# A change to a kernel

A Trainium2 kernel in raw Bass. Each change is traced through the code before it is run; then its result is given, and at the end why.

## The inputs

From the reference program:

~~~python
D_MODEL = 1024
BATCH = 1
SEQ = 128
DEPTH = 2
DEC_BATCH = 1
DEC_SEQ = 256
PAST_LEN = 128
GRID_W = 64
N_EVEN = (DEPTH + 1) // 2
N_ODD = DEPTH // 2
EPS = 1e-6
Q_BLOCK = 128
ROPE_THETA = 10000.0
SSD_HEADS = 16
SSD_HEADDIM = 64
SSD_INNER = SSD_HEADS * SSD_HEADDIM
SSD_GROUPS = 2
SSD_STATE = 64
SSD_CONV = 3
SSD_CHUNK = 128
SSD_CONV_DIM = SSD_INNER + 2 * SSD_GROUPS * SSD_STATE
MLA_HEADS = 8
MLA_Q_LORA = 256
MLA_KV_LORA = 128
MLA_NOPE = 64
MLA_ROPE = 32
MLA_V = 64
MLA_QK = MLA_NOPE + MLA_ROPE
EVEN_SPLITS = (SSD_INNER,
               SSD_INNER + SSD_CONV_DIM,
               SSD_INNER + SSD_CONV_DIM + SSD_HEADS,
               SSD_INNER + SSD_CONV_DIM + SSD_HEADS + MLA_Q_LORA)
E_IN = EVEN_SPLITS[-1] + MLA_KV_LORA + MLA_ROPE
E_OUT = SSD_INNER + MLA_HEADS * MLA_V
GQA_HEADS = 16
GQA_KV_HEADS = 4
GQA_HEAD_DIM = 64
ODD_SPLITS = (GQA_HEADS * GQA_HEAD_DIM, (GQA_HEADS + GQA_KV_HEADS) * GQA_HEAD_DIM)
O_OUT = GQA_HEADS * GQA_HEAD_DIM
TOP_K = 2
~~~

## The kernel

This version passes the check below. Parts that the changes do not touch are left out, as marked.

~~~python
import math
from contextlib import ExitStack
import numpy as np
import concourse.bass as bass
from concourse import mybir
P = 128
D = 1024
DC = D // P
T = 384
NT = T // P
DEPTH = 2
EPS = 1e-6
HS, PS, NS = 16, 64, 64
HG = HS // 2
HM, NOPE, ROPE, VM = 8, 64, 32, 64
QM = NOPE + ROPE
HQ, HKV, HD = 16, 4, 64
NE, NG, GS, FE = 16, 4, 4, 256
# ... lines 19 to 21 left out
SLOT = 3072
RING = 8
# ... lines 24 to 31 left out
S_MOE1 = S_OUTO + N_OUTO
N_SLOTS = S_MOE1 + N_MOE
BIG = 1e30
SMALL = [("ident", P), ("ones", P), ("tri_f", P), ("tri_b", P), ("mask_f", P), ("mask_b", P),
         ("cos_e", 2 * ROPE), ("sin_e", 2 * ROPE), ("cos_o", 2 * HD), ("sin_o", 2 * HD),
         ("g_mix", DEPTH * DC), ("g_ffn", DEPTH * DC), ("b_ada", DEPTH * 48), ("conv_w", 3 * CONV_C), ("conv_b", CONV_C),
# ... lines 38 to 44 stand in the diff
    OFF[_n] = (_at, _w)
    _at += _w
N_SMALL = _at
def build(nc, small_d, x_d, w_d, y_d, stf_d, stb_d, ckv_d, kpe_d, gk_d, gv_d):
    f32 = mybir.dt.float32
    ALU = mybir.AluOpType
    ACT = mybir.ActivationFunctionType
    AX = mybir.AxisListType
    MUL, ADD, SUB, MAX, MIN, EQ = ALU.mult, ALU.add, ALU.subtract, ALU.max, ALU.min, ALU.is_equal
    ctx = ExitStack()
    with ctx:
        sb = lambda name, n: ctx.enter_context(nc.sbuf_tensor(name, [P, n], f32))
        sem = lambda name: ctx.enter_context(nc.semaphore(name))
        ring = ctx.enter_context(nc.sbuf_tensor("ring", [P, RING, SLOT], f32))
        xT = ctx.enter_context(nc.sbuf_tensor("xT", [P, DC, T], f32))
# ... lines 60 to 66 stand in the diff
        def sm(name):
            o, w = OFF[name]
            return small[:, o:o + w]
        ident, ones = sm("ident"), sm("ones")
        tri = [sm("tri_f"), sm("tri_b")]
        mask = [sm("mask_f"), sm("mask_b")]
        def region(base, *widths):
            out, at = [], base
            for w in widths:
                out.append(U[:, at:at + w])
                at += w
            assert at <= U_SIZE, at
            return out
        mod = [misc[:, 0:96], misc[:, 96:192]]
# ... lines 81 to 100 left out
        h0 = [sm("h0")[:, 0:512], sm("h0")[:, 512:1024]]
# ... lines 102 to 108 left out
        mkt, mot = region(TAIL, HM * QM, HM * VM)
        mss = e_sm[:, 864:872]
        lsq = hTt[:, 0:1152]
        lr = [mkT[:, 0:384], mkT[:, 384:768]]
        qkv, gkT, gPb, gPTb, oT, gkt, gsq, got, odd_sm = region(
            0, NT * 1536, HKV * 512, 768, 768, 3072, 512, 1024, 1024, 200)
        qkv3 = qkv.rearrange("p (t n) -> p t n", t=NT)
        gkT3 = gkT.rearrange("p (h n) -> p h n", h=HKV)
# ... lines 117 to 128 stand in the diff
            xtok_ready xtok_used xdt_ready g_ready seg_ready dec_ready s_ready diag_done xw_ready st_done
# ... lines 130 to 138 stand in the diff
            jobs.append((name, by))
        STEPS = [(2, False), (1, True), (2, True), (0, True)]
        STATES = [(1,), (0,), (), (0, 1)]
        def attention_jobs(kind, heads):
            units = [(t, h) for t in range(NT) for h in range(heads)]
            job((kind, "s", 0), "A")
            for u in range(len(units)):
                if u + 1 < len(units):
                    job((kind, "s", u + 1), "A")
                job((kind, "pT", u), "D")
# ... lines 149 to 151 left out
        for l in range(DEPTH):
# ... lines 153 to 194 left out
            else:
                for s in range(N_INO):
                    for t in range(NT):
                        job(("in", s, t), "A" if s % 2 else "D")
                for t in range(NT):
                    job(("gqT", t, 0), "A")
                    job(("gqT", t, 1), "A")
                    job(("gkT", t), "A")
                job(("gkT", 3), "A")
                attention_jobs("gqa", HQ)
            for c in range(DC):
# ... lines 206 to 213 stand in the diff
        emptied, _cnt = [], {"A": 0, "D": 0}
        for n, by in jobs:
            _cnt[by] += 1
            emptied.append((by, _cnt[by]))
        free_of = {"A": S["free_act"], "D": S["free_dve"]}
        bank = lambda j: ps[:, j % RB, :]
# ... lines 220 to 222 left out
        TILE = [slice(P * t, P * t + P) for t in range(NT)]
        SEG = [slice(0, P), slice(P, T)]
        block = ctx.enter_context(nc.Block())
        @block.sync
        def _(sp):
            def load(n, at, wait):
                if wait is not None:
                    sp.wait_ge(S["slot_used"], wait)
                sp.dma_start(ring[:, at, :], w_d[bass.ds(n, 1), :, :].rearrange("a p n -> p (a n)")).then_inc(slot_full[at], 16)
# ... lines 232 to 238 left out
            sp.wait_ge(S["x_new"], 4 * DC)
            sp.dma_start(y_d, xT[:, :, :]).then_inc(outs["y"], 16)
            for n in outs:
                sp.wait_ge(outs[n], 16)
        @block.tensor
        def _(pe):
            at = [0]
            def fill(*name):
                j = at[0]
                assert jobs[j][0] == name, (jobs[j], name)
                if j >= RB:
                    by, n = emptied[j - RB]
                    pe.wait_ge(free_of[by], n)
                at[0] += 1
                return bank(j)
            def filled(ins):
                ins.then_inc(S["job_done"], 1)
            def slot(n):
                pe.wait_ge(slot_full[n % RING], 16 * (n // RING + 1))
                return ring[:, n % RING, :]
            def used(ins):
                ins.then_inc(S["slot_used"], 1)
            mm = pe.matmul
            def ada(l, j):
# ... lines 263 to 273 left out
                if j == N_ADA - 1:
                    pe.drain().then_inc(S["ada_done"], 1)
# ... lines 276 to 327 left out
            def project_out(l, n_k, cols, first, src):
                pe.wait_ge(S["o_ready"], NT * (l + 1))
                for j, n in enumerate(cols):
                    w = slot(first + j)[:, 0:n_k * P * n].rearrange("p (k n) -> p k n", k=n_k)
                    for m in range(n):
                        b = fill("out", l, sum(cols[:j]) + m)
                        ins = project("out", b[:, 0:T], lambda k: w[:, k, P * m:P * m + P], src, n_k)
                        filled(ins)
                    pe.drain().then_inc(S["slot_used"], 1)
            def moe(l):
                sum_squares(l, 1)
                pe.wait_ge(S["h_ready"], 2 * l + 2)
                b = fill("rt", l)
                wr = sm("w_router").rearrange("p (k e) -> p k e", k=DC)
# ... lines 342 to 393 stand in the diff
            sum_squares(0, 0)
            pe.wait_ge(S["h_ready"], 1)
            wdk = sm("w_dk").rearrange("p (k n) -> p k n", k=DC)
            b = fill("dk")
            for t in range(NT):
                ins = project("dk", b[:, 48 * t:48 * t + 48], lambda k: hT[:, k, TILE[t]], lambda k: wdk[:, k, :])
            filled(ins)
            for s in range(N_INE):
                w = slot(S_INE + s).rearrange("p (k n) -> p k n", k=DC)
# ... lines 403 to 412 left out
                pe.drain().then_inc(S["slot_used"], 1)
# ... lines 414 to 423 left out
            for i, (t, full) in enumerate(STEPS):
# ... lines 425 to 432 left out
                if full:
# ... lines 434 to 444 left out
                    def diag(u):
                        q, d = u // 2, u % 2
                        pe.wait_ge(S["s_ready"], base + u + 1)
                        for h in range(4):
                            hh = 4 * (q % 2) + h
# ... lines 450 to 523 left out
            for s in range(N_INO):
# ... lines 525 to 528 left out
                pe.drain().then_inc(S["slot_used"], 1)
# ... lines 530 to 554 left out
        def _(act):
            n_chain, n_taken = [0], [0]
            mine = [j for j, (_, by) in enumerate(jobs) if by == "A"]
            def link(ins):
                n_chain[0] += 1
                ins.then_inc(S["chain_act"], 1)
                act.wait_ge(S["chain_act"], n_chain[0])
            def take(*name):
                j = mine[n_taken[0]]
                assert jobs[j][0] == name, (jobs[j], name)
                act.wait_ge(S["job_done"], j + 1)
                n_taken[0] += 1
                return bank(j)
            def emptied_by(ins):
                ins.then_inc(S["free_act"], 1)
# ... lines 570 to 576 left out
            act.dma_start(xT[:, :, :], x_d).then_inc(S["in_x"], 16)
            act.wait_ge(S["in_small"], 16)
            A(condS, sm("cond"), ACT.Silu).then_inc(S["cond_ready"], 1)
            def norm(l, i):
                if l == 0 and i == 0:
                    act.wait_ge(S["in_x"], 16)
                else:
                    act.wait_ge(S["x_new"], DC * (2 * l + i))
                A(hT, xT[:, :, :], ACT.Square).then_inc(S["sq_ready"], 1)
# ... lines 586 to 589 left out
                act.sem_inc(S["free_act"], 1)
            def attention(kind, heads, Pb, nm, rs, oT_of):
                base = 0 if kind == "mla" else NT * HM
                units = [(t, h) for t in range(NT) for h in range(heads)]
                for u, (t, h) in enumerate(units):
# ... lines 595 to 602 left out
                    act.sem_inc(S["free_act"], 1)
# ... lines 604 to 606 left out
            def turned(kind, heads, t, oT_of):
                for k in range(heads // 8):
                    b = take(kind, "oT", t, k)
                    ins = act.copy(oT_of(t, k), b[:, 0:512].rearrange("p (c t) -> p c t", c=4))
                    emptied_by(ins)
                act.wait_ge(S["free_act"], emptied[index[(kind, "oT", t, heads // 8 - 1)]][1])
                act.sem_inc(S["o_ready"], 1)
            def qk_rsqrt(n_step, ss, n, scale):
                act.wait_ge(S["qk_sq"], n_step + 1)
                rsqrt(ss, ss, n, scale).then_inc(S["qk_r"], 1)
            def moe(l):
                norm(l, 1)
                b = take("rt", l)
# ... lines 620 to 637 stand in the diff
                act.wait_ge(S["xc_raw"], c + 1)
                A(xc3[:, c, :], xc3[:, c, :], ACT.Silu, bias=convb[:, c:c + 1]).then_inc(S["xc_ready"], 1)
            act.wait_ge(S["h_ready"], 1)
            for c in range(CONV_C):
                b = take("xbc", c)
# ... lines 643 to 646 left out
                act.copy(xr[c % 2][:, 1:129], b[:, 0:P])
                act.copy(xr[c % 2][:, 130:386], b[:, P:T]).then_inc(S["xr_ready"], 1)
                act.wait_ge(S["xr_ready"], c + 1)
                act.sem_inc(S["free_act"], 1)
# ... lines 651 to 653 left out
            for i, (lo, w) in enumerate([(0, 256), (256, 384), (640, 384)]):
                for t in range(NT):
                    b = take("z", i, t)
                    A(zs3[:, t, lo:lo + w], b[:, 0:w], ACT.Silu).then_inc(S["z_ready"], 1)
                    act.wait_ge(S["z_ready"], 3 * i + t + 1)
                    act.sem_inc(S["free_act"], 1)
# ... lines 660 to 669 left out
            for i, (t, full) in enumerate(STEPS):
# ... lines 671 to 678 left out
                act.sem_inc(S["xtok_ready"], 1)
                if full:
# ... lines 681 to 684 left out
                    act.sem_inc(S["g_ready"], 1)
# ... lines 686 to 690 left out
                    rsqrt(ssd_r, ssd_r, D).then_inc(S["ynorm_ready"], 1)
# ... lines 692 to 697 left out
            for k, n in ((0, 2 * P), (1, P)):
                b = take("sl", k)
                link(A(lr[k], b[:, 0:T], ACT.Ln, bias=EPS, scale=1.0 / n))
                act.sem_inc(S["free_act"], 1)
                A(lr[k], lr[k], ACT.Exp, scale=-0.5).then_inc(S["lr_ready"], 1)
            mkt3 = mkt.rearrange("p (h n) -> p h n", h=HM)
            def turn_qk(name, i, out):
                for hh in range(2):
                    b = take(name, i, hh)
                    act.copy(out(hh), b[0:QM, :].rearrange("p (h n) -> p h n", h=4)).then_inc(S["qkT_ready"], 1)
                    act.wait_ge(S["qkT_ready"], 2 * (i + (NT if name == "kT" else 0)) + hh + 1)
                    act.sem_inc(S["free_act"], 1)
            for t in range(NT):
# ... lines 711 to 714 left out
                act.sem_inc(S["qt_copied"], 1)
                qk_rsqrt(t, mss, QM, QM ** -0.5)
                turn_qk("qT", t, lambda hh: mqT3[0:QM, 4 * hh:4 * hh + 4, TILE[t]])
            for s in range(4):
# ... lines 719 to 724 left out
                act.sem_inc(S["qt_copied"], 1)
# ... lines 726 to 730 left out
            for s in range(1, N_INO, 2):
                for t in range(NT):
# ... lines 733 to 735 left out
                    act.copy(qkv3[:, t, 384 * s:384 * s + 384], b[:, 0:384]).then_inc(S["qkv_ready"], 1)
                    act.wait_ge(S["qkv_ready"], NT * (s // 2) + t + 1)
                    act.sem_inc(S["free_act"], 1)
            n_t = [2 * (NT + 4)]
            def turn_gqa(out, *name):
                b = take(*name)
                n_t[0] += 1
                act.copy(out, b[:, :].rearrange("p (h n) -> p h n", h=4)).then_inc(S["qkT_ready"], 1)
                act.wait_ge(S["qkT_ready"], n_t[0])
                act.sem_inc(S["free_act"], 1)
# ... lines 746 to 755 left out
        def _(dve):
            n_chain, n_taken = [0], [0]
            mine = [j for j, (_, by) in enumerate(jobs) if by == "D"]
            def link(ins):
                n_chain[0] += 1
                ins.then_inc(S["chain_dve"], 1)
                dve.wait_ge(S["chain_dve"], n_chain[0])
            def take(*name):
                j = mine[n_taken[0]]
                assert jobs[j][0] == name, (jobs[j], name)
                dve.wait_ge(S["job_done"], j + 1)
                n_taken[0] += 1
                return bank(j)
            def emptied_by(ins):
                ins.then_inc(S["free_dve"], 1)
            def after(*name):
                dve.wait_ge(S["job_done"], index[name] + 1)
            tt, ts, stt = dve.tensor_tensor, dve.tensor_scalar, dve.scalar_tensor_tensor
            def spread(ap, n):
                return ap.unsqueeze(2).broadcast_to([ap.shape[0], ap.shape[1], n])
            def over(ap, n):
# ... lines 777 to 779 left out
            def modulation(l):
                dve.wait_ge(S["ada_done"], l + 1)
                b_ada = sm("b_ada")[:, 48 * l:48 * l + 48]
                tt(mod[l].rearrange("p (c n) -> p c n", n=2), ps[:, 7, 0:96].rearrange("p (c n) -> p c n", n=2),
                   spread(b_ada, 2), ADD).then_inc(S["mod_ready"], 1)
# ... lines 785 to 799 left out
            def residual(l, part, name):
                gt = mod[l][:, 16 * part:16 * part + 16]
                for c in range(DC):
                    b = take(name, l, c)
                    for s in range(2):
                        ins = stt(xT[:, c, SEG[s]], b[:, SEG[s]], gt[:, 2 * c + s:2 * c + s + 1], xT[:, c, SEG[s]], MUL, ADD)
                    ins.then_inc(S["x_new"], 1)
                    dve.wait_ge(S["x_new"], DC * (2 * l + (part == 5)) + c + 1)
                    dve.sem_inc(S["free_dve"], 1)
# ... lines 809 to 819 left out
            def qk_norm(n_step, x, nh, n, gain, ss, tmp, cos, sin, rope_at):
                link(tt(tmp, x, x, MUL))
                dve.tensor_reduce(ss, tmp, AX.X, ADD).then_inc(S["qk_sq"], 1)
# ... lines 823 to 827 left out
            def attention(kind, heads, nm, rs, Pb, PTb, ot):
# ... lines 829 to 835 left out
                for u, (t, h) in enumerate(units):
# ... lines 837 to 844 left out
                    dve.sem_inc(S["free_dve"], 1)
# ... lines 846 to 854 left out
            def gates_of(l):
                fw = sm("first_wins")
                s, sel, msel, key, oh1, ms2, oh2 = rt48[1], rt48[2], rt48[3], rt48[4], rt48[5], rt48[6], rt48[7]
# ... lines 858 to 878 left out
                pick(rt12[9], rt12[8], NG, fw[:, 0:NG], rt3[0:2])
                link(tt(msel.rearrange("p (q n) -> p q n", n=GS), v, spread(rt12[9], GS), MUL))
                link(ts(rt12[10], rt12[9], -1.0, BIG, ADD, MUL))
                link(tt(msel.rearrange("p (q n) -> p q n", n=GS), msel.rearrange("p (q n) -> p q n", n=GS), spread(rt12[10], GS), ADD))
                pick(oh1, msel, NE, fw[:, NG:], rt3[2:4])
                link(stt(ms2, oh1, -3 * BIG, msel, MUL, ADD))
                pick(oh2, ms2, NE, fw[:, NG:], rt3[4:6])
                link(tt(oh1, oh1, oh2, ADD))
                link(tt(oh1, oh1, s, MUL))
                link(dve.tensor_reduce(rt3[6], cut3(oh1), AX.X, ADD))
# ... lines 889 to 924 stand in the diff
            dve.wait_ge(S["h_ready"], 1)
            for i in range(2):
                for c in (0, 129, 386):
                    link(dve.memset(xr[i][:, c:c + 1], 0.0))
            dve.sem_inc(S["xr_used"], 1)
            b = take("dk")
            emptied_by(dve.tensor_copy(dk, b[:, 0:144]))
            dve.wait_ge(S["free_dve"], 1)
            dve.sem_inc(S["dk_copied"], 1)
            cw = sm("conv_w")
            for c in range(CONV_C):
# ... lines 936 to 939 left out
                stt(o, r[:, 2:387], cw[:, 2 * CONV_C + c:2 * CONV_C + c + 1], o, MUL, ADD).then_inc(S["xc_raw"], 1)
# ... lines 941 to 953 left out
            dve.sem_inc(S["dt_ready"], 1)
            b = take("cum")
            emptied_by(ts(e96[4], b[:, 0:96], -1.0, None, MUL))
            dve.wait_ge(S["free_dve"], emptied[index[("cum",)]][1])
# ... lines 958 to 960 left out
            dve.wait_ge(S["free_dve"], emptied[index[("tot",)]][1])
            dve.sem_inc(S["cum_copied"], 1)
# ... lines 963 to 965 left out
            for i, (t, full) in enumerate(STEPS):
                dve.wait_ge(S["xtok_ready"], i + 1)
                col = lambda d: slice(48 * d + HS * t, 48 * d + HS * t + HS)
                if full:
# ... lines 970 to 972 left out
                    def segment(u):
# ... lines 974 to 982 left out
                        dve.sem_inc(S["free_dve"], 1)
                    def scores(u):
# ... lines 985 to 988 left out
                        tt(cut(dec[d], 4), cut(dec[d], 4), over(Gs2[q // 2], 4), MUL).then_inc(S["s_ready"], 1)
# ... lines 990 to 997 left out
                    if t:
                        for d in range(2):
                            for g in range(2):
                                b = take("off", i, d, g)
                                link(tt(cut(ytmp, 8), cut(b[:, 0:512], 8), spread(e96[5][:, 48 * d + HS * t + 8 * g:48 * d + HS * t + 8 * g + 8], PS), MUL))
                                dve.sem_inc(S["free_dve"], 1)
                                link(tt(ytok[:, 512 * g:512 * g + 512], ytok[:, 512 * g:512 * g + 512], ytmp, ADD))
                    dve.wait_ge(S["z_ready"], 3 * NT)
                    tt(ytok, ytok, zs3[:, t, :], MUL).then_inc(S["ysq_ready"], 1)
                    dve.wait_ge(S["ynorm_ready"], nfull + 1)
                    ts(ytok, ytok, ssd_r[:, 0:1], None, MUL).then_inc(S["ynormed"], 1)
                    after("yT", i, 1)
                    nfull += 1
                for d in STATES[i]:
                    link(tt(cut(xw, HS), cut(xtok, HS), spread(e96[7][:, col(d)], PS), MUL))
                    dve.sem_inc(S["xw_ready"], 1)
# ... lines 1014 to 1024 left out
                    dve.sem_inc(S["free_dve"], 1)
                    dve.sem_inc(S["st_done"], 1)
                dve.sem_inc(S["xtok_used"], 1)
            tt(lsq, lat, lat, MUL).then_inc(S["lsq_ready"], 1)
# ... lines 1029 to 1035 left out
            for k in range(NT + 4):
                s = k - NT
                dve.wait_ge(S["qt_copied"], k + 1)
                if s >= 0:
                    kpe = dk3[:, s, HS:48] if s < NT else sm("kpe_cache")
# ... lines 1041 to 1045 left out
                dve.sem_inc(S["qk_ready"], 1)
# ... lines 1047 to 1051 left out
            for n in ("ckv", "kpe", "stf", "stb"):
                dve.wait_ge(outs[n], 16)
            dve.sem_inc(S["xr_used"], 1)
# ... lines 1055 to 1058 left out
            dve.wait_ge(S["free_dve"], emptied[index[("in", 2, NT - 1)]][1])
            dve.wait_ge(S["qkv_ready"], 2 * NT)
            step = NT + 4
            for t in range(NT):
                for x, nh, g in ((qkv3[:, t, 0:1024], HQ, "gq_norm"), (qkv3[:, t, 1024:1280], HKV, "gk_norm")):
# ... lines 1064 to 1070 left out
                    dve.sem_inc(S["qk_ready"], 1)
# ... lines 1072 to 1074 left out
                link(dve.tensor_copy(cut(gkt, HKV)[:, :, 64 * i:64 * i + 64], cut(sm("k_cache"), HKV)))
            dve.sem_inc(S["qk_ready"], 1)
# ... lines 1077 to 1080 left out
        def _(pool):
            pool.wait_ge(S["dk_copied"], 1)
            pool.dma_start(kpe_d, dk3[:, 0, HS:48]).then_inc(outs["kpe"], 16)
            pool.wait_ge(S["st_done"], 4)
            pool.dma_start(stf_d, h0[0]).then_inc(outs["stf"], 16)
            pool.dma_start(stb_d, h0[1]).then_inc(outs["stb"], 16)
            pool.wait_ge(S["latn_ready"], 1)
            pool.dma_start(ckv_d, latT[:, 2, 0:P]).then_inc(outs["ckv"], 16)
            pool.wait_ge(S["qk_ready"], NT + 4 + 2)
            pool.dma_start(gk_d, qkv3[:, 0, 1024:1280]).then_inc(outs["gk"], 16)
            pool.dma_start(gv_d, qkv3[:, 0, 1280:1536]).then_inc(outs["gv"], 16)
def _constants():
    f = np.float32
    j, i = np.arange(P)[:, None], np.arange(P)[None, :]
# ... lines 1095 to 1100 stand in the diff
        half = n // 4
        inv = np.power(f(THETA), -np.arange(half, dtype=f) / f(half)).astype(f)
        cos, sin = [], []
        for pos in (tok // GRID_W, tok % GRID_W):
            ang = pos.astype(f)[:, None] * inv[None, :]
            cos += [np.cos(ang)] * 2
            sin += [-np.sin(ang), np.sin(ang)]
        for kind, parts in (("cos_", cos), ("sin_", sin)):
            a = np.concatenate(parts, axis=1).astype(f)
# ... lines 1110 to 1114 left out
def _rows(v):
    return np.tile(np.asarray(v).reshape(1, -1), (P, 1))
# ... lines 1117 to 1120 left out
def kernel(**inputs):
# ... lines 1122 to 1128 left out
    c.update(g_mix=_chunks(a["g_mix"]), g_ffn=_chunks(a["g_ffn"]), b_ada=_chunks(a["b_ada"]),
# ... lines 1130 to 1137 left out
             k_cache=a["cache_gqa_k"][0, 0].reshape(P, -1), v_cache=a["cache_gqa_v"][0, 0].reshape(P, -1),
             h0=np.concatenate([state(a["state_ssd_fwd"]), state(a["state_ssd_bwd"])], axis=1),
# ... lines 1140 to 1142 left out
    slots = np.zeros((N_SLOTS, P, SLOT), w_in.dtype)
# ... lines 1144 to 1159 left out
    ins = [nc.dram_tensor(n, v.shape, mybir.dt.from_np(v.dtype), kind="ExternalInput").ap() for n, v in arrays.items()]
# ... lines 1161 to 1170 left out
~~~

## The check

Each version is built for the chip and then run in the instruction-level simulator with its race detector on. The run must end, and the outputs must be finite and agree with the reference within bounds. A version can fail by a data race, a semaphore race, a deadlock, NaN or inf, wrong values, a read of memory that it has not written, or a refusal by the build. The simulator fills memory that was never written with NaN and refuses most reads of bytes that still belong to an earlier tile. The race detector takes semaphore waits and drains, with what follows from them, as order. Queue order serves between TensorE's matmuls and transposes, except in the row-tile case below; on another engine it does not order a compute instruction's write after an earlier compute instruction's read, whatever the distance. It also counts as data races, when nothing orders them, two engines on one PSUM bank and 32-partition quadrant, reads included; two matmuls from different row tiles of one tiling mode into one bank and quadrant; and two Pool instructions in which different Q7 cores both read or both write the same 16 partitions, the cores being counted from each operand's start partition. A wait on an engine's compute instruction covers its earlier compute instructions. Most reads of SBUF or PSUM bytes last written under another tensor's name are refused, padding included.

## Change 1, to the kernel above

~~~diff
--- before.py
+++ after.py
@@ -38,7 +38,7 @@
          ("ssd_norm", DC), ("q_a_norm", 2), ("kv_a_norm", 1), ("cond", 2 * DC),
          ("q_norm", QM), ("k_norm", QM), ("gq_norm", HD), ("gk_norm", HD), ("router_bias", NE),
          ("a_log", 2 * HS), ("dt_bias", 2 * HS), ("d_skip", HS), ("first_wins", NG + NE),
-         ("ckv_cache", P), ("kpe_cache", ROPE), ("k_cache", HKV * HD), ("v_cache", HKV * HD), ("h0", 2 * HG * PS),
+         ("slots", P), ("ckv_cache", P), ("kpe_cache", ROPE), ("k_cache", HKV * HD), ("v_cache", HKV * HD), ("h0", 2 * HG * PS),
          ("w_router", DC * NE), ("w_dk", DC * 48), ("w_q_b", 2 * HM * QM), ("w_kv_b", HM * (NOPE + VM))]
 OFF, _at = {}, 0
 for _n, _w in SMALL:
@@ -60,7 +60,7 @@
         hTt = sb("hT", DC * T)
         small = sb("small", N_SMALL)
         misc = sb("misc", 256)
-        U_SIZE = 15240
+        U_SIZE = 15110
         U = sb("U", U_SIZE)
         ps = ctx.enter_context(nc.psum_tensor("ps", [P, 8, 512], f32))
         hT = hTt[:, :].rearrange("p (c t) -> p c t", c=DC)
@@ -117,12 +117,21 @@
         gqT3 = hTt[:, :].rearrange("p (h n) -> p h n", h=8)
         oT3 = oT.rearrange("p (c t) -> p c t", c=8)
         gnm, grs, gss = odd_sm[:, 0:48], odd_sm[:, 48:96], odd_sm[:, 96:112]
-        yacc, sil, act_b, actT, gcur, rt = region(0, NT * D, 512, 512, 512, NT * GS, 1600)
-        yacc3 = yacc.rearrange("p (t n) -> p t n", t=NT)
+        htok, xg, xgT, S_sb, sel, yacc, sil, act_b, actT, rt = region(
+            0, NT * D, D, NT * D, NT * T, NT * P, NT * D, 512, 512, 512, 1100)
+        htok3 = htok.rearrange("p (t n) -> p t n", t=NT)
+        xgT3 = xgT.rearrange("p (b n) -> p b n", b=NT)
+        yacc3 = yacc.rearrange("p (b n) -> p b n", b=NT)
         rt48 = [rt[:, 48 * i:48 * i + 48] for i in range(12)]
         rt12 = [rt[:, 576 + 12 * i:576 + 12 * i + 12] for i in range(12)]
         rt3 = [rt[:, 720 + 3 * i:720 + 3 * i + 3] for i in range(8)]
         gates = rt48[11]
+        posm = rt[:, 760:772]
+        gslot = rt[:, 776:776 + NT * GS]
+        gcur = rt[:, 824:824 + NT * GS]
+        pcol = rt[:, 804:807]
+        flags_f = rt[:, 808:816]
+        flags = rt[:, 816:824].bitcast(mybir.dt.int32)
         names = """in_small in_x cond_ready ada_done mod_ready sq_ready ss_used r_ready h_ready ab_ready slot_used job_done
             free_act free_dve chain_dve chain_act xr_ready xr_used xc_raw xc_ready z_ready lat_copied
             dk_copied e_in e_mid dt_ready cum_copied e_cum
@@ -130,9 +139,13 @@
             ytok_ready ysq_ready ynorm_ready ynormed yT_ready ssd_done lsq_ready lr_ready latn_ready
             qt_copied qk_sq qk_r qk_ready kt_nope qkT_ready
             max_ready p_ready pt_ready pv_done o_tok o_ready x_new
-            qkv_ready rt_exp gates_ready sil_ready act_ready tr_done trc_ready dn_done acc_ready au_done gcur_ready""".split()
+            qkv_ready rt_exp gates_ready flags_ready
+            sel_ready xg_done xg_copied gslot_ready xgT_done xgT_by_act xgT_by_dve ysum_ready sc_done sc_used gcur_ready""".split()
         S = {n: sem(n) for n in names}
         slot_full = [sem(f"slot_full{i}") for i in range(RING)]
+        steps = "au_done sil_ready act_ready tr_done trc_ready dn_done acc_ready".split()
+        MAIN = {n: sem(n) for n in steps}
+        OVER = {n: sem("over_" + n) for n in steps}
         outs = {n: sem("stored_" + n) for n in ("y", "stf", "stb", "ckv", "kpe", "gk", "gv")}
         jobs = []
         def job(name, by):
@@ -206,8 +219,9 @@
                 job(("out", l, c), "D")
             job(("ss", l, 1), "A")
             job(("rt", l), "A")
-            for c in range(DC):
-                job(("moe", l, c), "D")
+            for j in range(2 * NT):
+                job(("htok", l, j), "A")
+            job(("pos", l), "D")
         RB = 5
         index = {n: i for i, (n, _) in enumerate(jobs)}
         assert len(index) == len(jobs)
@@ -342,52 +356,110 @@
                 for t in range(NT):
                     ins = project("rt", b[:, NE * t:NE * t + NE], lambda k: hT[:, k, TILE[t]], lambda k: wr[:, k, :])
                 filled(ins)
+                for j in range(2 * NT):
+                    b = fill("htok", l, j)
+                    for c in range(4):
+                        ins = pe.transpose(b[:, P * c:P * c + P], hT[:, 4 * (j % 2) + c, TILE[j // 2]], ident)
+                    filled(ins)
+                pe.wait_ge(S["gates_ready"], l + 1)
+                b = fill("pos", l)
+                for t in range(NT):
+                    for v in range(t + 1):
+                        mm(b[:, NG * t:NG * t + NG], ones if v < t else tri[0], rt12[9][:, NG * v:NG * v + NG], start=(v == 0), stop=(v == t))
+                for v in range(NT):
+                    ins = mm(b[:, 12:16], ones, rt12[9][:, NG * v:NG * v + NG], start=(v == 0), stop=(v == NT - 1))
+                filled(ins)
                 for by in "AD":
                     pe.wait_ge(free_of[by], max([n for o, n in emptied[:at[0]] if o == by]))
                 pe.wait_ge(S["mod_ready"], 2)
-                pe.wait_ge(S["gates_ready"], l + 1)
+                pe.wait_ge(S["flags_ready"], l + 1)
                 first = S_MOE1 if l else S_MOE0
-                n_u = 4 * NT
-                tot = NG * n_u * l
                 with pe.Fori(0, NG) as g:
-                    def down(v):
-                        e, t = v // NT, v % NT
-                        a2 = (first + 2 * e + 1) % RING
-                        pe.wait_ge(S["act_ready"], g * n_u + (tot + v + 1))
-                        for j in range(2):
-                            ins = pe.transpose(ps[:, 2 + v % 2, P * j:P * j + P], act_b[:, 256 * (v % 2) + P * j:256 * (v % 2) + P * j + P], ident)
-                        ins.then_inc(S["tr_done"], 1)
-                        pe.wait_ge(S["trc_ready"], g * n_u + (tot + v + 1))
-                        if v >= 2:
-                            pe.wait_ge(S["acc_ready"], g * n_u + (tot + v - 1))
-                        for hh in range(2):
-                            for j in range(2):
-                                ins = mm(ps[:, 4 + 2 * (v % 2) + hh, :], actT[:, 256 * (v % 2) + P * j:256 * (v % 2) + P * j + P],
-                                         ring[:, a2, 1024 + 1024 * j + 512 * hh:1024 + 1024 * j + 512 * hh + 512], start=(j == 0), stop=(j == 1))
-                        ins.then_inc(S["dn_done"], 1)
-                        if t == NT - 1:
-                            pe.drain().then_inc(S["slot_used"], 2)
-                    for u in range(n_u):
-                        e, t = u // NT, u % NT
+                    def count(per_group, n):
+                        return g * per_group + (per_group * NG * l + n)
+                    def gather(b):
+                        pe.wait_ge(S["sel_ready"], count(NT, b + 1))
+                        for t in range(NT):
+                            p = sel[:, P * t:P * t + P]
+                            for h in range(2):
+                                mm(ps[:, 4 + h, :], p, htok3[:, t, 512 * h:512 * h + 512], start=(t == 0), stop=(t == NT - 1))
+                            mm(ps[:, 6, 0:GS], p, gcur[:, GS * t:GS * t + GS], start=(t == 0), stop=(t == NT - 1))
+                        for t in range(NT):
+                            ins = pe.transpose(ps[:, 3, P * t:P * t + P], sel[:, P * t:P * t + P], ident)
+                        ins.then_inc(S["xg_done"], 1)
+                        pe.wait_ge(S["xg_copied"], count(NT, b + 1))
+                        pe.wait_ge(S["gslot_ready"], count(NT, b + 1))
+                        for c in range(DC):
+                            ins = pe.transpose(ps[:, 2 + c // 4, P * (c % 4):P * (c % 4) + P], xg[:, P * c:P * c + P], ident)
+                        ins.then_inc(S["xgT_done"], 1)
+                        pe.wait_ge(S["xgT_by_act"], count(NT, b + 1))
+                        pe.wait_ge(S["xgT_by_dve"], count(NT, b + 1))
+                    def up(e, b, M, bank_, per, n):
                         a1, a2 = (first + 2 * e) % RING, (first + 2 * e + 1) % RING
-                        if t == 0:
-                            pe.wait_ge(slot_full[a1], g * 16 + 16 * ((first + 2 * e) // RING + 1))
-                            pe.wait_ge(slot_full[a2], g * 16 + 16 * ((first + 2 * e + 1) // RING + 1))
-                        if u >= 2:
-                            pe.wait_ge(S["act_ready"], g * n_u + (tot + u - 1))
                         for k in range(DC):
                             w = ring[:, a1, 512 * k:512 * k + 512] if k < 6 else ring[:, a2, 512 * (k - 6):512 * (k - 6) + 512]
-                            ins = mm(ps[:, u % 2, :], hT[:, k, TILE[t]], w, start=(k == 0), stop=(k == DC - 1))
-                        ins.then_inc(S["au_done"], 1)
-                        if u:
-                            down(u - 1)
-                    down(n_u - 1)
-                    pe.wait_ge(S["acc_ready"], g * n_u + (tot + n_u))
-                for c in range(DC):
-                    b = fill("moe", l, c)
-                    for t in range(NT):
-                        ins = pe.transpose(b[:, P * t:P * t + P], yacc3[:, t, P * c:P * c + P], ident)
-                    filled(ins)
+                            ins = mm(ps[:, bank_, :], xgT3[:, b, P * k:P * k + P], w, start=(k == 0), stop=(k == DC - 1))
+                        ins.then_inc(M["au_done"], 1)
+                    def down(e, M, at_, bank_t, bank_y, per, n):
+                        a2 = (first + 2 * e + 1) % RING
+                        pe.wait_ge(M["act_ready"], count(per, n + 1))
+                        for j in range(2):
+                            ins = pe.transpose(ps[:, bank_t, P * j:P * j + P], act_b[:, 256 * at_ + P * j:256 * at_ + P * j + P], ident)
+                        ins.then_inc(M["tr_done"], 1)
+                        pe.wait_ge(M["trc_ready"], count(per, n + 1))
+                        if n:
+                            pe.wait_ge(M["acc_ready"], count(per, n))
+                        for h in range(2):
+                            for j in range(2):
+                                ins = mm(ps[:, bank_y + h, :], actT[:, 256 * at_ + P * j:256 * at_ + P * j + P],
+                                         ring[:, a2, 1024 + 1024 * j + 512 * h:1024 + 1024 * j + 512 * h + 512], start=(j == 0), stop=(j == 1))
+                        ins.then_inc(M["dn_done"], 1)
+                    def scatter(b):
+                        pe.wait_ge(S["ysum_ready"], count(NT, b + 1))
+                        for c in range(DC):
+                            if c >= 4:
+                                pe.wait_ge(S["sc_used"], count(NT * DC, DC * b + c - 3))
+                            mm(ps[:, 4 + c % 4, 0:T], yacc3[:, b, P * c:P * c + P], S_sb[:, T * b:T * b + T],
+                               start=True, stop=True).then_inc(S["sc_done"], 1)
+                        pe.wait_ge(S["sc_used"], count(NT * DC, DC * b + DC))
+                    over = [pe.value_load(flags[0:1, bass.ds(g * 2 + b, 1)], min_val=0, max_val=1) for b in range(2)]
+                    gather(0)
+                    for b in (1, 2):
+                        with pe.If(over[b - 1]):
+                            gather(b)
+                        with pe.Else():
+                            for k in ("xg_done", "xgT_done"):
+                                pe.wait_ge(S[k], count(NT, b))
+                                pe.sem_inc(S[k], 1)
+                    for e in range(GS):
+                        for a in (first + 2 * e, first + 2 * e + 1):
+                            pe.wait_ge(slot_full[a % RING], g * 16 + 16 * (a // RING + 1))
+                        if e >= 2:
+                            pe.wait_ge(MAIN["act_ready"], count(GS, e - 1))
+                        up(e, 0, MAIN, e % 2, GS, e)
+                        if e:
+                            down(e - 1, MAIN, (e - 1) % 2, 2, 4, GS, e - 1)
+                            pe.drain().then_inc(S["slot_used"], 2)
+                        for b in (1, 2):
+                            n = 2 * e + b - 1
+                            with pe.If(over[b - 1]):
+                                up(e, b, OVER, 3, 2 * GS, n)
+                                down(e, OVER, 0, 3, 6, 2 * GS, n)
+                                pe.wait_ge(OVER["acc_ready"], count(2 * GS, n + 1))
+                            with pe.Else():
+                                for k in ("au_done", "tr_done", "dn_done"):
+                                    if n:
+                                        pe.wait_ge(OVER[k], count(2 * GS, n))
+                                    pe.sem_inc(OVER[k], 1)
+                    down(GS - 1, MAIN, (GS - 1) % 2, 2, 4, GS, GS - 1)
+                    pe.drain().then_inc(S["slot_used"], 2)
+                    scatter(0)
+                    for b in (1, 2):
+                        with pe.If(over[b - 1]):
+                            scatter(b)
+                        with pe.Else():
+                            pe.wait_ge(S["sc_done"], count(NT * DC, DC * b))
+                            pe.sem_inc(S["sc_done"], DC)
             pe.wait_ge(S["in_small"], 16)
             for j in range(N_ADA):
                 ada(0, j)
@@ -620,18 +692,49 @@
                 A(rt48[0], b[:, 0:48], ACT.Exp, scale=-1.0).then_inc(S["rt_exp"], 1)
                 act.wait_ge(S["rt_exp"], l + 1)
                 act.sem_inc(S["free_act"], 1)
-                n_u = 4 * NT
-                tot = NG * n_u * l
+                for j in range(2 * NT):
+                    b = take("htok", l, j)
+                    emptied_by(act.copy(htok3[:, j // 2, 512 * (j % 2):512 * (j % 2) + 512], b[:, :]))
+                act.wait_ge(S["flags_ready"], l + 1)
                 with act.Fori(0, NG) as g:
-                    def turned_act(v):
-                        act.wait_ge(S["tr_done"], g * n_u + (tot + v + 1))
-                        act.copy(actT[:, 256 * (v % 2):256 * (v % 2) + 256], ps[:, 2 + v % 2, 0:256]).then_inc(S["trc_ready"], 1)
-                    for u in range(n_u):
-                        act.wait_ge(S["au_done"], g * n_u + (tot + u + 1))
-                        A(sil[:, 256 * (u % 2):256 * (u % 2) + 256], ps[:, u % 2, 0:256], ACT.Silu).then_inc(S["sil_ready"], 1)
-                        if u:
-                            turned_act(u - 1)
-                    turned_act(n_u - 1)
+                    def count(per_group, n):
+                        return g * per_group + (per_group * NG * l + n)
+                    def gather(b):
+                        act.wait_ge(S["xg_done"], count(NT, b + 1))
+                        act.copy(S_sb[:, T * b:T * b + T], ps[:, 3, 0:T])
+                        act.copy(xg, ps[:, 4:6, :].rearrange("p a n -> p (a n)")).then_inc(S["xg_copied"], 1)
+                        act.wait_ge(S["xgT_done"], count(NT, b + 1))
+                        act.copy(xgT3[:, b, 512:1024], ps[:, 3, :]).then_inc(S["xgT_by_act"], 1)
+                    def silu(M, at_, bank_, per, n):
+                        act.wait_ge(M["au_done"], count(per, n + 1))
+                        A(sil[:, 256 * at_:256 * at_ + 256], ps[:, bank_, 0:256], ACT.Silu).then_inc(M["sil_ready"], 1)
+                    def turned_act(M, at_, bank_t, per, n):
+                        act.wait_ge(M["tr_done"], count(per, n + 1))
+                        act.copy(actT[:, 256 * at_:256 * at_ + 256], ps[:, bank_t, 0:256]).then_inc(M["trc_ready"], 1)
+                    over = [act.value_load(flags[0:1, bass.ds(g * 2 + b, 1)], min_val=0, max_val=1) for b in range(2)]
+                    gather(0)
+                    for b in (1, 2):
+                        with act.If(over[b - 1]):
+                            gather(b)
+                        with act.Else():
+                            for k in ("xg_copied", "xgT_by_act"):
+                                act.wait_ge(S[k], count(NT, b))
+                                act.sem_inc(S[k], 1)
+                    for e in range(GS):
+                        silu(MAIN, e % 2, e % 2, GS, e)
+                        if e:
+                            turned_act(MAIN, (e - 1) % 2, 2, GS, e - 1)
+                        for b in (1, 2):
+                            n = 2 * e + b - 1
+                            with act.If(over[b - 1]):
+                                silu(OVER, b - 1, 3, 2 * GS, n)
+                                turned_act(OVER, 0, 3, 2 * GS, n)
+                            with act.Else():
+                                for k in ("sil_ready", "trc_ready"):
+                                    if n:
+                                        act.wait_ge(OVER[k], count(2 * GS, n))
+                                    act.sem_inc(OVER[k], 1)
+                    turned_act(MAIN, (GS - 1) % 2, 2, GS, GS - 1)
             norm(0, 0)
             convb = sm("conv_b")
             def conv_silu(c):
@@ -889,36 +992,90 @@
                 link(dve.reciprocal(rt3[7], rt3[6]))
                 link(tt(cut3(gates), cut3(oh1), spread(rt3[7], NE), MUL))
                 dve.sem_inc(S["gates_ready"], 1)
+                b = take("pos", l)
+                link(tt(posm, b[:, 0:12], rt12[9], MUL))
+                for n in range(2):
+                    link(ts(flags_f.rearrange("p (g n) -> p g n", n=2)[:, :, n], b[:, 12:16], float(P * (n + 1)), None, ALU.is_gt))
+                link(dve.tensor_copy(flags, flags_f))
+                dve.sem_inc(S["free_dve"], 1)
+                dve.sem_inc(S["flags_ready"], 1)
             def moe(l):
                 norm(l, 1)
-                if l:
-                    for n in ("gk", "gv"):
-                        dve.wait_ge(outs[n], 16)
+                for n in ("gk", "gv") if l else ("ckv", "kpe"):
+                    dve.wait_ge(outs[n], 16)
                 dve.wait_ge(S["rt_exp"], l + 1)
                 gates_of(l)
-                link(dve.memset(yacc, 0.0))
-                n_u = 4 * NT
-                tot = NG * n_u * l
                 gates3 = gates.rearrange("p (t e) -> p t e", t=NT)
+                posm3 = posm.rearrange("p (t g) -> p t g", t=NT)
+                gt = mod[l][:, 16 * 5:16 * 6]
                 with dve.Fori(0, NG) as g:
-                    def add(v):
-                        t = v % NT
-                        dve.wait_ge(S["dn_done"], g * n_u + (tot + v + 1))
-                        tt(yacc3[:, t, :].rearrange("p (k n) -> p k n", k=2), yacc3[:, t, :].rearrange("p (k n) -> p k n", k=2),
-                           ps[:, 4 + 2 * (v % 2):6 + 2 * (v % 2), :], ADD).then_inc(S["acc_ready"], 1)
-                    dve.tensor_copy(gcur.rearrange("p (t e) -> p t e", t=NT), gates3[:, :, bass.ds(g * GS, GS)]).then_inc(S["gcur_ready"], 1)
+                    def count(per_group, n):
+                        return g * per_group + (per_group * NG * l + n)
+                    def gather(b):
+                        for t in range(NT):
+                            ins = ts(sel[:, P * t:P * t + P], sm("slots"), float(P * b), pcol[:, t:t + 1], ADD, EQ)
+                        ins.then_inc(S["sel_ready"], 1)
+                        dve.wait_ge(S["xg_done"], count(NT, b + 1))
+                        dve.tensor_copy(gslot[:, GS * b:GS * b + GS], ps[:, 6, 0:GS]).then_inc(S["gslot_ready"], 1)
+                        dve.wait_ge(S["xgT_done"], count(NT, b + 1))
+                        dve.tensor_copy(xgT3[:, b, 0:512], ps[:, 2, :]).then_inc(S["xgT_by_dve"], 1)
+                    def product(e, b, M, at_, bank_, per, n):
+                        dve.wait_ge(M["sil_ready"], count(per, n + 1))
+                        stt(act_b[:, 256 * at_:256 * at_ + 256], ps[:, bank_, 256:512], gslot[:, GS * b + e:GS * b + e + 1],
+                            sil[:, 256 * (at_ if M is MAIN else b - 1):256 * (at_ if M is MAIN else b - 1) + 256], MUL, MUL).then_inc(M["act_ready"], 1)
+                    def add(e, b, M, bank_y, per, n):
+                        dve.wait_ge(M["dn_done"], count(per, n + 1))
+                        y = yacc3[:, b, :].rearrange("p (k n) -> p k n", k=2)
+                        if e:
+                            ins = tt(y, y, ps[:, bank_y:bank_y + 2, :], ADD)
+                        else:
+                            ins = dve.tensor_copy(y, ps[:, bank_y:bank_y + 2, :])
+                        ins.then_inc(M["acc_ready"], 1)
+                    def scatter(b):
+                        dve.wait_ge((MAIN if b == 0 else OVER)["acc_ready"], count(GS, GS) if b == 0 else count(2 * GS, 2 * (GS - 1) + b))
+                        dve.sem_inc(S["ysum_ready"], 1)
+                        for c in range(DC):
+                            dve.wait_ge(S["sc_done"], count(NT * DC, DC * b + c + 1))
+                            for q in range(2):
+                                ins = stt(xT[:, c, SEG[q]], ps[:, 4 + c % 4, SEG[q]], gt[:, 2 * c + q:2 * c + q + 1], xT[:, c, SEG[q]], MUL, ADD)
+                            ins.then_inc(S["sc_used"], 1)
+                    over = [dve.value_load(flags[0:1, bass.ds(g * 2 + b, 1)], min_val=0, max_val=1) for b in range(2)]
+                    dve.tensor_copy(gcur.rearrange("p (t e) -> p t e", t=NT), gates3[:, :, bass.ds(g * GS, GS)])
+                    dve.tensor_copy(pcol.unsqueeze(2), posm3[:, :, bass.ds(g, 1)]).then_inc(S["gcur_ready"], 1)
                     dve.wait_ge(S["gcur_ready"], g + (NG * l + 1))
-                    for u in range(n_u):
-                        e, t = u // NT, u % NT
-                        if u >= 3:
-                            dve.wait_ge(S["acc_ready"], g * n_u + (tot + u - 1))
-                        dve.wait_ge(S["sil_ready"], g * n_u + (tot + u + 1))
-                        stt(act_b[:, 256 * (u % 2):256 * (u % 2) + 256], ps[:, u % 2, 256:512], gcur[:, GS * t + e:GS * t + e + 1],
-                            sil[:, 256 * (u % 2):256 * (u % 2) + 256], MUL, MUL).then_inc(S["act_ready"], 1)
-                        if u:
-                            add(u - 1)
-                    add(n_u - 1)
-                residual(l, 5, "moe")
+                    gather(0)
+                    for b in (1, 2):
+                        with dve.If(over[b - 1]):
+                            gather(b)
+                        with dve.Else():
+                            for k in ("sel_ready", "gslot_ready", "xgT_by_dve"):
+                                dve.wait_ge(S[k], count(NT, b))
+                                dve.sem_inc(S[k], 1)
+                    for e in range(GS):
+                        product(e, 0, MAIN, e % 2, e % 2, GS, e)
+                        if e:
+                            add(e - 1, 0, MAIN, 4, GS, e - 1)
+                        for b in (1, 2):
+                            n = 2 * e + b - 1
+                            with dve.If(over[b - 1]):
+                                product(e, b, OVER, 0, 3, 2 * GS, n)
+                                add(e, b, OVER, 6, 2 * GS, n)
+                            with dve.Else():
+                                for k in ("act_ready", "acc_ready"):
+                                    if n:
+                                        dve.wait_ge(OVER[k], count(2 * GS, n))
+                                    dve.sem_inc(OVER[k], 1)
+                    add(GS - 1, 0, MAIN, 4, GS, GS - 1)
+                    scatter(0)
+                    for b in (1, 2):
+                        with dve.If(over[b - 1]):
+                            scatter(b)
+                        with dve.Else():
+                            dve.sem_inc(S["ysum_ready"], 1)
+                            dve.wait_ge(S["sc_used"], count(NT * DC, DC * b))
+                            dve.sem_inc(S["sc_used"], DC)
+                dve.wait_ge(S["sc_used"], NT * DC * NG * (l + 1))
+                dve.sem_inc(S["x_new"], DC)
             dve.wait_ge(S["in_small"], 16)
             modulation(0)
             norm(0, 0)
@@ -1095,6 +1252,7 @@
     c = {"ident": (i == j).astype(f), "ones": np.ones((P, P), f),
          "tri_f": (j <= i).astype(f), "tri_b": (j >= i).astype(f),
          "mask_f": np.where(j <= i, f(0), f(-BIG)), "mask_b": np.where(j >= i, f(0), f(-BIG)),
+         "slots": np.tile(np.arange(1, P + 1).astype(f), (P, 1)),
          "first_wins": np.tile(np.concatenate([np.arange(NG, 0, -1), np.arange(NE, 0, -1)]).astype(f), (P, 1))}
     tok = np.arange(2 * P)
     for name, n in (("e", ROPE), ("o", HD)):
~~~

### Trace

1. Hunks in order.
 - `SMALL` gains `slots` (128 words); `U_SIZE` goes from 15240 to 15110.
 - MoE region: `htok` 0:3072, `xg` to 4096, `xgT` to 7168, `S_sb` to 8320, `sel` to 8704, `yacc` to 11776, `sil` to 12288, `act_b` to 12800, `actT` to 13312, `rt` to 14412. New `posm`, `gslot`, `gcur`, `pcol`, `flags_f` and `flags` lie inside `rt`.
 - Semaphores: eleven new names, and seven step names split into MAIN and OVER.
 - Jobs: the eight `moe` jobs become six `htok` (A) and one `pos` (D).
 - PE: token transposes, `pos` counts, then per group gather (banks 2 to 6), up (0, 1, 3), down (2, 4, 5; over 3, 6, 7) and scatter (4 to 7), with If/Else on `over`.
 - ACT: `htok` copies, `S_sb`, `xg`, half of `xgT`, `sil`, `actT`.
 - DVE: `posm`, `flags`, `sel`, `gslot`, products, adds, residual into `xT`. The waits on `outs` now cover `ckv`/`kpe` at layer 0 and `gk`/`gv` at layer 1.
 - `_constants` fills `slots` with 1..128 on each row.

2. Space. `small` sums to 6679 words, taking CONV_C = 1280/128 = 10. Ring 24576 + xT 3072 + hT 3072 + misc 256 + U 15110 + small 6679 = 52765 words = 211060 bytes. The limit by the Trainium skill's SBUF page is about 208 KiB = 212992. The earlier version took 52767 words, so the total shrinks by 8 bytes. The MoE region ends at 14412 and the odd one at 14024, both under 15110. The even region's widths are left out, so its assert cannot be evaluated.

3. Subtiles of `rt`. rt48 ends at 576, rt12 at 720, rt3 at 744. posm is 760:772, gslot 776:788, pcol 804:807, flags_f 808:816, flags 816:824, gcur 824:836. None overlap. Whether `pick` uses further scratch in `rt` is left out.

4. Positions. `mm(b[...], ones if v < t else tri[0], rt12[9]...)` computes lhsT.T @ rhs. `tri_f[j,i] = j<=i` gives an inclusive count. For t=2: all of tile 0, all of tile 1, then the prefix of tile 2. Each group closes before the next `start` clears the bank's bits, so no partial sum is lost. `posm` is 0 for tokens outside the group, and `slots` starts at 1, so `(slots + 128b) == pcol` never selects them. This is sound.

5. The gather chain for g=0, b=0. DVE writes gcur and pcol and waits `gcur_ready` 1, which covers both copies. It then writes `sel` and raises `sel_ready`. PE waits 1, fills banks 4, 5, 6 and 3, and raises `xg_done`. ACT reads 3, 4, 5 while DVE reads 6: different banks. PE waits on `xg_copied` and `gslot_ready` before writing 2 and 3. ACT then reads 3 and DVE reads 2. DVE rewrites `sel` for b=1 only after `xgT_done`, which covers PE's earlier reads. No conflict.

6. MAIN buffers. `product(2)` rewrites act_b[0:256], last transposed in `down(0)`. That is issued before `up(2)`, and matmuls complete in program order, so `au_done` 3, then `sil_ready` 3, covers it. `add(1)` reads yacc after `dn_done` 2, which PE gave after `acc_ready` 1. Both close when only MAIN runs.

7. Does OVER share anything live with MAIN? Take e=0, b=1 with `over[0]` = 1. MAIN `product(0, ...)` writes act_b[0:256] and PE reads it only in `down(0, MAIN, 0, ...)` at e=1. Between them DVE runs `product(e, b, OVER, 0, 3, ...)`, also writing act_b[0:256]. PE's `up(e, b, OVER, 3, ...)` waits for no MAIN `act_ready` of this e. So the MAIN activation is overwritten before its transpose.

8. `sil` is similar. `silu(OVER, b - 1, ...)` with b=1 writes sil[0:256], which MAIN `product(0)` reads on DVE. ACT waits only for OVER `au_done`, which PE raises without any `act_ready` from e=0. Nothing orders the ACT write after the DVE read: a data race whenever some group holds more than 128 of the 384 tokens. The mean is 96 per group, so this depends on routing; it can happen already in layer 0.

9. Else branches. With no overflow, PE at e=0 increments each OVER counter for n=0 and n=1, waiting for 1 before the second. ACT and DVE do likewise on their own counters. Scatter: DVE waits `sc_used` 8b and adds 8; PE does the same with `sc_done`. Per group that is 24, matching `count(NT * DC, ...)`. The counts agree.

10. Who last used U 0:3072 before the `htok` copies? In layer 1, qkv lies at 0:4608, and Pool issues `pool.dma_start(gk_d, qkv3[:, 0, 1024:1280])` and the gv store from 1280:1536, with completion on `outs["gk"]` and `outs["gv"]`. `htok3[:, 1, :]` is 1024:2048. For j=2 ACT writes 1024:1536, exactly the stored bytes.

11. Is that write ordered after the DMA reads? DVE executes `norm(l, 1)`, then `dve.wait_ge(outs[n], 16)`, then `gates_of(l)`. PE starts the transposes after `pe.wait_ge(S["h_ready"], 2 * l + 2)`, that is 4, which is needed already for `rt` and comes from DVE's norm, before its waits on `outs`. `pe.wait_ge(S["gates_ready"], l + 1)` follows all six `htok` transposes. The fill for j=2 waits for the job five back, namely `out` 7 (ss, rt, htok 0, htok 1 lie between), freed before the norm. ACT takes `htok` by `job_done` alone.

12. Could `rt` hold ACT until DVE has passed? DVE waits for `rt_exp`, which ACT raises; the dependence runs from ACT to DVE. The only printed waits on gk and gv are DVE's and SP's final ones. Pool's issue waits on `qk_ready`, but the Trainium skill's DMA page says landing is known only from the full completion count. The old code's first write there was DVE's `memset(yacc, 0.0)`, after the waits; the new first writer is ACT, outside them. No branch or routing avoids this.

13. Layer 0. The old `memset(yacc)` covered 0:3072 without waiting for ckv or kpe. The new regions above 6220 are written after DVE's ckv/kpe wait: S_sb and xg go through `xg_done`, which needs `sel_ready`. The even layout is left out, so no fault is claimed there.

14. Weighing. The unordered ACT write over the gk/gv stores in layer 1 is met on every input. The OVER/MAIN sharing of `sil` and `act_b` may strike earlier, in layer 0, if a group overflows; its `sil` part is a race too. Values might also go wrong, but the detector should report an unordered access first. The forecast is a data race.

Verdict before the run: it fails with a data race (chance of passing: 5 in 100).

### Result

The version failed with a data race.

~~~text
RaceCondition: Single-core race (core 0)
WRITE(U) without proper synchronization with prior op READ(U) which is DVE instruction #442, but this WRITE is only synchronized with DVE instructions through #441.
Prior Instruction I-6878 : DVE TensorScalarPtr wait:S[sil_ready]>=R[DVE_tmp_6875] out=[dt.float32@U_set+12288:[[15110, 128], [1, 256]]] in=[dt.float32@ps_set+256:[[4096, 128], [1, 256]], dt.float32@U_set+14088:[[15110, 128], [1, 1]], dt.float32@U_set+11776:[[15110, 128], [1, 256]]] op0=AluOpType.mult reverse0=False op1=AluOpType.mult reverse1=False apply_transpose=False is_tensor_scalar_addr=False is_scalar_tensor_tensor=True is_tensor_tensor_scan=False negate_second_output=False  update:S[act_ready]++1
Current Instruction I-4941 : ACT Activation wait:S[over_au_done]>=R[Activation_tmp_4938] out=[dt.float32@U_set+11776:[[15110, 128], [1, 256]]] in=[dt.float32@ps_set+1536:[[4096, 128], [1, 256]], 0, 1, 0] func=ActivationFunctionType.Silu  update:S[over_sil_ready]++1
~~~

## Trying a fix

Step 8 found it: I-4941, `silu(OVER, b - 1, ...)` with b=1, writes `sil` at U+11776 while MAIN product I-6878 may still read it. A third slot ends the sharing. Step 7's `act_b` and steps 10 to 12's `htok` over the gk/gv stores need mending too.

~~~diff
--- before.py
+++ after.py
@@ -119,5 +119,5 @@
         gnm, grs, gss = odd_sm[:, 0:48], odd_sm[:, 48:96], odd_sm[:, 96:112]
         htok, xg, xgT, S_sb, sel, yacc, sil, act_b, actT, rt = region(
-            0, NT * D, D, NT * D, NT * T, NT * P, NT * D, 512, 512, 512, 1100)
+            0, NT * D, D, NT * D, NT * T, NT * P, NT * D, 768, 768, 512, 1100)
         htok3 = htok.rearrange("p (t n) -> p t n", t=NT)
         xgT3 = xgT.rearrange("p (b n) -> p b n", b=NT)
@@ -412,5 +412,5 @@
                         for h in range(2):
                             for j in range(2):
-                                ins = mm(ps[:, bank_y + h, :], actT[:, 256 * at_ + P * j:256 * at_ + P * j + P],
+                                ins = mm(ps[:, bank_y + h, :], actT[:, 256 * (at_ % 2) + P * j:256 * (at_ % 2) + P * j + P],
                                          ring[:, a2, 1024 + 1024 * j + 512 * h:1024 + 1024 * j + 512 * h + 512], start=(j == 0), stop=(j == 1))
                         ins.then_inc(M["dn_done"], 1)
@@ -445,5 +445,5 @@
                             with pe.If(over[b - 1]):
                                 up(e, b, OVER, 3, 2 * GS, n)
-                                down(e, OVER, 0, 3, 6, 2 * GS, n)
+                                down(e, OVER, 2, 3, 6, 2 * GS, n)
                                 pe.wait_ge(OVER["acc_ready"], count(2 * GS, n + 1))
                             with pe.Else():
@@ -689,4 +689,6 @@
             def moe(l):
                 norm(l, 1)
+                for n in ("gk", "gv") if l else ("ckv", "kpe"):
+                    act.wait_ge(outs[n], 16)
                 b = take("rt", l)
                 A(rt48[0], b[:, 0:48], ACT.Exp, scale=-1.0).then_inc(S["rt_exp"], 1)
@@ -728,5 +730,5 @@
                             n = 2 * e + b - 1
                             with act.If(over[b - 1]):
-                                silu(OVER, b - 1, 3, 2 * GS, n)
+                                silu(OVER, 2, 3, 2 * GS, n)
                                 turned_act(OVER, 0, 3, 2 * GS, n)
                             with act.Else():
@@ -1023,5 +1025,5 @@
                         dve.wait_ge(M["sil_ready"], count(per, n + 1))
                         stt(act_b[:, 256 * at_:256 * at_ + 256], ps[:, bank_, 256:512], gslot[:, GS * b + e:GS * b + e + 1],
-                            sil[:, 256 * (at_ if M is MAIN else b - 1):256 * (at_ if M is MAIN else b - 1) + 256], MUL, MUL).then_inc(M["act_ready"], 1)
+                            sil[:, 256 * at_:256 * at_ + 256], MUL, MUL).then_inc(M["act_ready"], 1)
                     def add(e, b, M, bank_y, per, n):
                         dve.wait_ge(M["dn_done"], count(per, n + 1))
@@ -1059,5 +1061,5 @@
                             n = 2 * e + b - 1
                             with dve.If(over[b - 1]):
-                                product(e, b, OVER, 0, 3, 2 * GS, n)
+                                product(e, b, OVER, 2, 3, 2 * GS, n)
                                 add(e, b, OVER, 6, 2 * GS, n)
                             with dve.Else():
~~~

OVER gets its own third slot in `sil` and `act_b`; its two blocks follow each other through `acc_ready`. `actT` stays shared, since PE consumes each copy before the next transpose. The region ends at 14924, under 15110. ACT waits for the stores before writing `rt48[0]` or `htok`; Pool issues them without needing ACT's later work. Moving `rt` by 512 words over the left-out even layout and faults hidden later are the remaining risks. Chance of passing: 77 in 100.

The patched version passed the check.

The run confirms that the patched version passes the check; it was not run on a chip. It cures the `sil` fault and keeps the overflow blocks. The `act_b` slot and the ACT waits were not tested alone. Whether the layer-0 wait on `ckv`/`kpe` is needed depends on the left-out even layout. Standing before `take("rt", l)`, the waits also hold the router `Exp` behind the stores; for `htok` they could follow it.

## Why change 1 failed

The rule is the message's, with the Trainium skill's overview page behind it: engines are ordered only by semaphores, and an unsynced access to the same memory is a real hazard. A chip could read a wrong `sil`. Before the change, PE's wait on `act_ready` for `u >= 2` guarded the two alternating halves: a half was refilled only after DVE's product had read it.

The trace in hindsight. Step 8 decided it and names the exact pair. Step 13 is false: the old MoE region did end at 6220, but `xg` is 3072:4096, below it, and `rt48[0]`, above it, is written by ACT's router `Exp`, which does not wait for DVE's `ckv`/`kpe` wait. Step 14 put the gk/gv stores first but allowed that the OVER/MAIN sharing might strike earlier; the reported race is that one.

Steps 10 to 12 follow from the printed waits, but no run reported that fault, and step 12's claim that no branch avoids the fault leans on left-out ACT lines. The `act_b` sharing of step 7 is gone from the patched version, and no run reported it. The result settles that some group exceeds 128 tokens. The even layout in steps 2 and 13, and `pick` scratch in step 3, rested on left-out lines.

To carry over. When a block, conditional or not, is put between the stages of a software pipeline, list each scratch buffer it shares with the pipeline. For each one, find the order that proves every pending read is finished before the block writes, or give the block a buffer of its own.
